# A change to a kernel

A Trainium2 kernel in raw Bass. Each change is traced through the code before it is run; then its result is given, and at the end why.

## The inputs

From the reference program:

~~~python
D_MODEL = 1024
BATCH = 1
SEQ = 2048
DEPTH = 1
D_MIX = D_MODEL
D_A = D_MIX // 4
D_B = D_MIX // 4
D_C = D_MIX // 2
A_HEADS = 4
A_HEAD_DIM = D_A // A_HEADS
SGU_CHUNK = 128
CONV_WIDTH = 31
C_HEADS = 4
C_HEAD_DIM = D_C // C_HEADS
HGRN_CHUNK = 64
LN_EPS = 1e-5
DEEPNORM_ALPHA = (2 * DEPTH) ** 0.25
DEEPNORM_BETA = (8 * DEPTH) ** -0.25
SPLIT_SIZES = (D_A, D_A, D_A, D_B, D_B, D_B, D_C, D_C, D_C, D_C)
D_IN = 3 * D_A + 3 * D_B + 4 * D_C
_first_inputs = first_inputs
_narrow_inputs = first_inputs
D_MIX_2 = D_MODEL
POOL_WINDOWS = (2, 4, 8, 16)
N_POOL_GROUPS = len(POOL_WINDOWS)
POOL_WIDTH = D_MIX_2 // 4
POOL_GROUP = POOL_WIDTH // N_POOL_GROUPS
DIFF_WIDTH = D_MIX_2 // 2
DIFF_HEAD_DIM = 64
DIFF_HEADS = DIFF_WIDTH // (2 * DIFF_HEAD_DIM)
SB_WIDTH = D_MIX_2 - POOL_WIDTH - DIFF_WIDTH
SB_HEAD_DIM = 64
SB_HEADS = SB_WIDTH // SB_HEAD_DIM
D_IN_2 = POOL_WIDTH + 3 * DIFF_WIDTH + 3 * SB_WIDTH
D_FF = -(-(8 * D_MODEL) // (3 * 256)) * 256
Q_BLOCK = 128
def setup_inputs(seed=0):
    out = dict(first_inputs(seed))
    for name, value in second_inputs(seed + 1).items():
        if name != "x":
            out[name + "_2"] = value
    return out
def setup_inputs(seed=0):
    import zlib
    import numpy as np
    out = dict(_drawn_inputs(seed))
    spreads = {}
    factors = {'lam_q2_2': 64.0, 'lam_k2_2': 64.0}
    for name, (base, spread) in spreads.items():
        noise = np.random.default_rng([zlib.crc32(name.encode()), seed]).standard_normal(out[name].shape)
        drawn = base * np.exp(spread * noise) if base else spread * noise
        out[name] = __import__('jax').numpy.asarray(drawn.astype(out[name].dtype))
    for name, factor in factors.items():
        out[name] = (out[name] * factor).astype(out[name].dtype)
    return out
~~~

## The kernel

This version passes the check below. Parts that the changes do not touch are left out, as marked.

~~~python
from contextlib import ExitStack
import concourse.bass as bass
import numpy as np
from concourse import mybir
F32 = mybir.dt.float32
F32R = mybir.dt.float32r
BF16 = mybir.dt.bfloat16
U8 = mybir.dt.uint8
ALU = mybir.AluOpType
ACT = mybir.ActivationFunctionType
AX = mybir.AxisListType
D = 1024
SUB = 512
NT = SUB // 128
# ... lines 15 to 19 left out
EPS = 1e-6
TAPS = 31
HALO = TAPS - 1
SCALE = 0.125
BIG = -1e30
LEVELS = (1, 2, 4, 8, 16, 32, 64)
PV = {}
# ... lines 27 to 33 stand in the diff
N_A, N_B, N_C, N_F = 28, 8, 20, 3 * NF
T_A, T_B, T_C, T_E, T_F = 0, 28, 36, 56, 64
N_TILES = 64 + N_F
class Step:
    def __init__(self, queue, fn, end, slot=None):
        self.queue, self.fn, self.end, self.slot = queue, fn, end, slot
# ... lines 40 to 47 left out
class Queue:
# ... lines 49 to 51 left out
    def do(self, fn, ns):
        self.now += ns
        s = Step(self, fn, self.now)
        self.items.append(s)
        return s
# ... lines 57 to 63 left out
    def wait(self, *steps):
        for s in steps:
            if s is not None:
                s.wanted = True
                self.now = max(self.now, s.end + 60)
                self.items.append((s,))
# ... lines 70 to 75 left out
    def play(self, e):
        seen = {}
        for s in self.items:
            if isinstance(s, tuple):
                s = s[0]
                sem = s.slot.sem if s.slot is not None else s.queue.sem
                if seen.get(id(sem), 0) < s.value:
                    seen[id(sem)] = s.value
                    e.wait_ge(sem, s.value)
            elif s.slot is not None:
                s.fn(e).then_inc(s.slot.sem, 16)
            elif s.wanted:
# ... lines 88 to 90 left out
def width(ap):
    return int(np.prod(ap.shape[1:]))
def volume(ap):
    return 4 * int(np.prod(ap.shape))
# ... lines 95 to 98 left out
        self.gen, self.at, self.light, self.need = gen, at, light, None
class Weaver:
    def __init__(self, pe):
        self.pe, self.lanes, self.ev = pe, [], {}
# ... lines 103 to 116 left out
    def ready(self):
# ... lines 118 to 121 left out
    def sides(self, until=None):
        now = self.pe.now
        self.budget = min(self.budget + self.share * (now - self.last), 2500.0)
        while until is None or self.pe.now < until:
            r = [ln for ln in self.ready() if ln.at <= (self.pe.now if until is None else until)
# ... lines 127 to 136 left out
    def push(self):
        r = self.ready()
# ... lines 139 to 142 left out
    def run(self, main):
        for y in main:
            if y is None:
                self.sides()
            elif isinstance(y, tuple):
# ... lines 148 to 156 left out
class Region:
    def __init__(self, halves):
        self.halves = halves
        self.ready, self.free = [()] * 4, [()] * 4
# ... lines 161 to 165 left out
def build(nc, x_t, x_n, wts, pv, rows, sgu_wt, sgu_bb, masks, pool_w, out, n_sub, dump=None):
    T = n_sub * SUB
    ctx = ExitStack()
    with ctx:
        def sem(name):
            return ctx.enter_context(nc.semaphore(name))
        pe, act, dve, pool, sp = (Queue(sem(n)) for n in ("s_pe", "s_act", "s_dve", "s_pool", "s_sp"))
        W = Weaver(pe)
        ev = W.ev
# ... lines 175 to 187 left out
        pvt = sb("pvt", [128, PV_N])
# ... lines 189 to 199 left out
        ident = pvt[:, PV["ident"]]
        def place(*sets):
            size = [sum(-(-(int(np.prod(shape[1:])) * (1 if dt == U8 else 4)) // 32) * 32 for _, shape, dt in a)
                    for a in sets]
            got = {}
            largest = size.index(max(size))
# ... lines 206 to 212 left out
        def two(name, shape, dt=F32, n=2):
            return [(f"{name}{i}", shape, dt) for i in range(n)]
        m = place([("Ub", [128, 2, 16 + SUB], F32)], two("GS", [128, SUB]))
        Ub, GS = m["Ub"], [m["GS0"], m["GS1"]]
        m = place([("R", [128, NT, D], F32)],
                  two("QS", [128, SUB], F32, 4) + two("PT", [128, 16 + SUB]))
        R = m["R"]
        QS = [m[f"QS{i}"] for i in range(4)]
        PT = [m[f"PT{i}"] for i in range(2)]
        A = sb("Z0b", [128, 2, 2, 2, SUB], F32R)
# ... lines 223 to 229 stand in the diff
                     ("BG", [128, 2, SUB], F32), ("Vb", [128, NT, 256], F32), ("UG", [128, 2, SUB], F32),
                     ("uu", [128, SUB], F32), ("uc", [128, NT, 256], F32),
                     ("gb", [128, 2, D], F32), ("JK", [128, D], F32), ("DG", [128, SUB], F32)],
                  two("KS", [128, 2048], F32R, 3) + [("DQ", [128, 4, SUB], F32R),
                   ("P0", [128, 2048], F32), ("P1", [128, 2056], F32), ("P2", [128, 2048], F32)] + two("TP", [128, SUB])
                  + two("OR", [128, NT, 128]) + [("PY", [128, SUB], F32), ("PY2", [128, 128], F32), ("DV", [128, 16, 128], F32),
                   ("gf", [128, D], F32)]
                  + two("OS", [128, SUB]) + two("AF", [128, SUB]))
        sguw, sgub, sgug, lmask, Ib, St, Hc, acc, sg, BG, Vb, UG, uu, uc, gb, JK, DG = (
# ... lines 239 to 246 stand in the diff
        bank = [ctx.enter_context(nc.psum_tensor(f"bank{i}", [128, 512], F32)) for i in range(8)]
        def dram(name, shape, dt=F32):
            return nc.dram_tensor(name, shape, dt, kind="Internal").ap()
        Yd = dram("Yd", [n_sub, 4, 128, 2, SUB])
        X1d = dram("X1d", [T, D])
        Y2d = dram("Y2d", [n_sub, 4, 128, 2, SUB])
# ... lines 253 to 260 stand in the diff
            return pe.do(lambda e: e.transpose(o, a, ident), 109)
        table = {"now": None}
        def actv(o, i, f, **kw):
            ns = 0.84 * width(i) + 190 + (91 if "accum_out" in kw else 0)
            if f not in (ACT.Copy, ACT.Square, ACT.Identity) and f != table["now"]:
                table["now"] = f
                ns += 1280
            return act.do(lambda e: e.activation(o, i, f, **kw), ns)
        def tt(o, a, b, op, q=None):
            q = q or dve
            return q.do(lambda e: e.tensor_tensor(o, a, b, op), 2.1 * width(o) + 60 if q is pool else 1.04 * width(o) + 70)
        def ts(o, a, s1, s2, op0, op1=None, **kw):
            ns = (1.04 if in_psum(a) or "accum_out" in kw else 0.8) * width(o) + 80
            if op1 is None:
                return dve.do(lambda e: e.tensor_scalar(o, a, s1, s2, op0, **kw), ns)
            return dve.do(lambda e: e.tensor_scalar(o, a, s1, s2, op0, op1, **kw), ns)
        def stt(o, a, s, b, op0, op1, **kw):
            return dve.do(lambda e: e.scalar_tensor_tensor(o, a, s, b, op0, op1, **kw), 1.04 * width(o) + 130)
        def pcol(name, j=0):
            return pvt[:, PV[name].start + j:PV[name].start + j + 1]
        def bc(ap, n, at=1):
            shape = list(ap.shape)
            return ap.unsqueeze(at).to_broadcast(shape[:at] + [n] + shape[at:])
# ... lines 284 to 290 left out
        def rstd(out_ap, var_ap, scale, eps_ap, after):
            act.wait(*after)
            a = actv(out_ap, var_ap, ACT.Sqrt, scale=scale, bias=eps_ap)
            dve.wait(a)
            return dve.do(lambda e: e.reciprocal(out_ap, out_ap), 6.3 * width(out_ap) + 70)
        raw_free = [None] * NRAW
        def fetch(i, src, stored=()):
            sp.wait(raw_free[i], *stored)
            return load(f"raw{i}", raw[i][:, :], src)
        def parts_of(src, d, hi, lo, free, q):
            act.wait(d, *free)
            a = actv(hi, src, ACT.Copy)
            q.wait(a, d, *free)
            return a, tt(lo, src, hi.bitcast(F32), ALU.subtract, q)
        def split(i, d, hi, lo, free=(), q=None):
# ... lines 306 to 328 left out
        def make(upto):
            while w_made[0] < min(upto, len(order)):
                j = w_made[0]
                used = w_used.get(j - NSLOT)
# ... lines 333 to 351 left out
        for j in range(4):
            Z[1].ready[j] = parts_of(R[:, j, :], x_in[j], Z[1].pair(j, 0), Z[1].pair(j, 1), (), dve)
            if j < 2:
                make(j + 1)
        make(NSLOT)
        ev["R read",] = tuple(x for r in Z[1].ready for x in r)
        c_pv = load("c_pv", pvt[:, :], pv)
        c_rows = load("c_rows", gb[:, :, :], rows[:, 0:2 * D].rearrange("p (a n) -> p a n", a=2))
# ... lines 360 to 372 stand in the diff
        ln_eps, rms_eps = eps_t[:, 0:1], eps_t[:, 1:2]
        sp.wait(c_zero)
        for g in range(4):
            c_poolw = sp.dma(poolw[64 * (g % 2):64 * (g % 2) + 64, g // 2, 64 * (g % 2):64 * (g % 2) + 64],
                             pool_w[g], slot("c_poolw"))
        pool.wait(c_sguw)
        c_tril = pool.do(lambda e: e.affine_select(
            sguw[:, :, :], sguw[:, :, :], [[0, 4], [1, 128]], ALU.is_ge, 0.0, base=0, channel_multiplier=-1), 600)
        act.wait(c_pv)
        actv(ident_bf[:, :], ident, ACT.Copy)
        actv(mask_bf[:, 0, :], pvt[:, PV["mask_diff"]], ACT.Copy)
        c_mask_bf = actv(mask_bf[:, 1, :], pvt[:, PV["mask_sb"]], ACT.Copy)
        lb_raw = pvt[:, PV["hgrn_lb"]]
        dve.wait(c_pv)
        a = tt(lbt[:, 0, :], lb_raw, lb_raw, ALU.subtract)
        act.wait(a)
        a = actv(lbt[:, 0, :], lbt[:, 0, :], ACT.Exp)
        dve.wait(a)
        a = dve.do(lambda e: e.reciprocal(lbt[:, 1, :], lbt[:, 0, :]), 100)
        dve.wait(a)
        a = tt(lbt[:, 1, :], lbt[:, 1, :], lbt[:, 0, :], ALU.mult)
        dve.wait(a)
        a = tt(lbt[:, 2, :], lbt[:, 1, :], lbt[:, 1, :], ALU.subtract)
        dve.wait(a)
        c_lb = ts(lbt[:, 3, :], lbt[:, 2, :], -1.0, 1.0, ALU.mult, ALU.add)
        lam_in = pvt[:, PV["lam"]].rearrange("p (a n) -> p a n", a=4)
        a = tt(lamp[:, :, :], lam_in[:, 0::2, :], lam_in[:, 1::2, :], ALU.mult)
        dve.wait(a)
        a = dve.do(lambda e: e.tensor_reduce(lamv[:, 0:2], lamp[:, :, :], AX.X, ALU.add), 200)
        act.wait(a)
        a = actv(lamv[:, 2:4], lamv[:, 0:2], ACT.Exp)
        dve.wait(a)
        a = tt(lamv[:, 4:5], lamv[:, 3:4], lamv[:, 2:3], ALU.subtract)
# ... lines 406 to 418 left out
        def fm(tile, z, o):
            j, = tile
            hi, lo = whi[j % NSLOT], wlo[j % NSLOT]
            for k in range(KB):
                c = slice(128 * k, 128 * k + 128)
                pe.wait(*z.ready[k // 2])
                mm(o, hi[:, c], z.block(k, 0), k == 0, False)
                mm(o, hi[:, c], z.block(k, 1), False, False)
                w_used[j] = mm(o, lo[:, c], z.block(k, 0), False, k == KB - 1)
# ... lines 428 to 431 left out
        def tm(tiles, z, t, o, halves=(0, 1), fresh=True):
            tsl = slice(128 * t, 128 * t + 128)
            for half in halves:
                j = tiles[half]
                hi, lo = whi[j % NSLOT], wlo[j % NSLOT]
                order = (2, 3, 0, 1) if half else (0, 1, 2, 3)
                for q in order:
                    k = 4 * half + q
                    c = slice(256 * q, 256 * q + 256)
                    pe.wait(*z.ready[k // 2])
                    mm(o, z.block(k, 0)[:, tsl], hi[:, c], k == 0 and fresh, False)
                    mm(o, z.block(k, 1)[:, tsl], hi[:, c], False, False)
                    w_used[j] = mm(o, z.block(k, 0)[:, tsl], lo[:, c], False, k == 5)
                yield
                if half == 0:
                    make(tiles[0] + NSLOT)
        def tm_pairs(expect, z, evac, late=None, need=lambda p: ()):
            tiles = take(2, expect)
            if late is not None:
                banks = []
                for p in range(2):
                    yield [next_bank()]
                    banks.append(gemm_bank())
                    for q in range(2):
                        yield from tm(tiles, z, 2 * p + q, bank[banks[p]][:, 256 * q:256 * q + 256], (0,), q == 0)
                for k in late:
                    yield k
                yield [x for r in z.ready for x in r]
            for p in range(2):
                if late is not None:
                    b = banks[p]
# ... lines 463 to 465 left out
                for q in range(2):
                    yield from tm(tiles, z, 2 * p + q, bank[b][:, 256 * q:256 * q + 256],
# ... lines 468 to 470 left out
                bank_free[b] = evac(bank[b], p, w_used[tiles[1]])
        def fm_block(expect, z, evac):
            tile = take(1, expect)
            yield [next_bank()] + [x for r in z.ready for x in r]
# ... lines 475 to 479 left out
        def split_into(z, j, src, stored=(), after=None):
            d = fetch(NW, src, stored)
# ... lines 482 to 484 left out
            z.ready[j] = split(NW, d, z.pair(j, 0), z.pair(j, 1), z.free[j])
        def split_x(s, z):
            for j in range(4):
                yield from split_into(z, j, x_t[s, j])
                yield [z.ready[j][1]]
        def to(dst, f, key, after=(), eng=None):
            def evac(b, m):
                act.wait(m, *after)
                a = actv(dst, b, f)
# ... lines 494 to 496 left out
        def phase_a(s):
# ... lines 498 to 508 left out
            for c in range(2):
                def evac(b, p, m, c=c):
                    act.wait(m, c_mask, ev.get(("o read", s - 1, 0)), ev.get(("o read", s - 1, 1)))
                    a = actv(Ib[:, 2 * p:2 * p + 2, 256 * c:256 * c + 256],
                             b[:, :].rearrange("p (a n) -> p a n", a=2), ACT.Copy)
# ... lines 514 to 516 left out
            for hp in range(2):
# ... lines 518 to 521 left out
                elif s > 0:
                    yield ("y stored", s - 1, 1)
                prev = ev.get(("y stored", s, 0) if hp else ("y stored", s - 1, 1))
                prev = prev or ()
                for j in range(2):
                    yield from blk(to(Fb[j][:, :], ACT.Sigmoid, ("f", s, hp, j), prev))
                for j in range(2):
                    yield from blk(to(Qb[j][:, :], ACT.Silu, ("q", s, hp, j), prev))
                W.add(hgrn(s, hp))
                for j in range(2):
                    yield from blk(to(Gb[j][:, :], ACT.Silu, ("g", s, hp, j), prev))
# ... lines 533 to 536 left out
                prev = ev.get(("conv y stored", s - 1)) or ()
                for j in range(2):
                    yield from blk(to(sg[:, :], ACT.Sigmoid, ("glu", s, j),
                                      tuple(prev) + (ev.get(("h", s, 0)) if j else None,)))
                    def evac(b, m, j=j):
                        dve.wait(m, ev["glu", s, j], ev.get(("halo", s - 1)), c_zero)
                        a = tt(Hc[:, j, HALO:HALO + SUB], b, sg[:, :], ALU.mult)
# ... lines 544 to 551 left out
                prev = ev.get(("sgu y stored", s - 1)) or ()
                for j in range(2):
                    yield from blk(to(UG[:, j, :], ACT.Silu, ("ag", s, j), tuple(prev)))
                def evac(b, p, m):
                    act.wait(m, *prev)
                    a = actv(Vb[:, 2 * p:2 * p + 2, :], b[:, :].rearrange("p (a n) -> p a n", a=2),
# ... lines 558 to 561 left out
                for j in range(2):
                    def evac(b, m, j=j):
                        act.wait(m, ev.get(("ug", s, 0)) if j else ev.get(("ug", s - 1, 1)))
                        a = actv(uu[:, :], b, ACT.Gelu_apprx_tanh)
                        dve.wait(a, ev["ag", s, j])
                        ev["ug", s, j] = tt(UG[:, j, :], UG[:, j, :], uu[:, :], ALU.mult)
                        return a
                    yield from blk(evac)
                W.add(sgu(s))
            assert n[0] == T_A + N_A
            z.free = [(last_used(),)] * 4
            ev["A done", s] = True
        def hgrn(s, hp):
            S4 = [b[:, :].rearrange("p (c t) -> p c t", c=NT) for b in (bank[2], bank[3])]
# ... lines 576 to 583 stand in the diff
                a = ts(Fb[j][:, :], Fb[j][:, :], lbt[:, 3, h:h + 1], lbt[:, 2, h:h + 1], ALU.mult, ALU.add)
                dve.wait(a)
# ... lines 586 to 594 stand in the diff
                ready = [None, None]
                for j in range(2):
                    yield [scored[j]]
                    dve.wait(scored[j])
                    if L == 0:
                        ready[j] = tt(Qb[j][:, :], Qb[j][:, :], Fb[j][:, :], ALU.mult)
                    else:
                        tl = tot[j].rearrange("p (n two) -> p n two", two=2)
                        nb = SUB // (2 * L)
                        qv = Qb[j][:, :].rearrange("p (n two l) -> p n two l", two=2, l=L)
                        kv = Kb[j][:, :].rearrange("p (n two l) -> p n two l", two=2, l=L)
                        tt(qv[:, :, 1, :], qv[:, :, 1, :], bc(tl[:, :, 0], L, 2), ALU.mult)
                        nt = Tb[j][:, at:at + nb]
# ... lines 608 to 629 stand in the diff
            for j in range(2):
                h = 2 * hp + j
                yield [ev["ops", j], free[j]]
                pe.wait(ev["ops", j], free[j])
                for c in range(NT):
                    t = slice(128 * c, 128 * c + 128)
                    m = tr(A[j][:, t], Kb[j][:, t])
                act.wait(m)
                ev["kT", j] = actv(Fb[j][:, :], A[j][:, :], ACT.Copy)
            for j in range(2):
                h = 2 * hp + j
                yield [ev["kT", j], ev["i", s, hp, 0], ev["i", s, hp, 1], free[2 + j]]
                pe.wait(ev["kT", j], ev["i", s, hp, 0], ev["i", s, hp, 1], free[2 + j])
                for c in range(NT):
                    t = slice(128 * c, 128 * c + 128)
                    m = mm(B[j][:, t], Fb[j][:, t], Ib[:, c, 128 * h:128 * h + 128], True, True)
                dve.wait(m)
                ev["dS", j] = m
            states = [[], []]
            for c in range(NT - 1):
                for j in range(2):
                    h = 2 * hp + j
                    t = slice(128 * c, 128 * c + 128)
                    src = St[:, h, :] if c == 0 else SS[j][:, c - 1, :]
                    dve.wait(ev["dS", j], ev.get(("St", h)) if c == 0 else states[j][-1])
# ... lines 655 to 662 stand in the diff
                    mm(A[j][:, t], Sb[j][:, t], Ib[:, c, 128 * h:128 * h + 128], True, False)
                    m = mm(A[j][:, t], Qb[j][:, t], st, False, True)
                ev["o", j] = m
                dve.wait(m)
                ev["St", h] = stt(St[:, h, :], SS[j][:, 2, :], tot[j][:, 3:4], B[j][:, 384:512], ALU.mult, ALU.add)
                free[2 + j] = ev["St", h]
# ... lines 669 to 671 left out
            for j in range(2):
                ss = cols(4)
                act.wait(ev["o", j])
                for c in range(NT):
                    a = actv(Fb[j][:, 128 * c:128 * c + 128], A[j][:, 128 * c:128 * c + 128], ACT.Square,
# ... lines 677 to 679 left out
            for j in range(2):
                rr = rstd(rs[j], rs[j], 1.0 / 128, ln_eps, (ev["ss", j],))
                dve.wait(rr, ev["o", j])
                on = Kb[j][:, :].rearrange("p (c t) -> p c t", c=NT)
                ev["on", j] = tt(on, S4[j], bc(rs[j], 128, 2), ALU.mult)
                free[j] = ev["on", j]
            stored = []
            for j in range(2):
# ... lines 688 to 690 left out
                for c in range(NT):
                    t = slice(128 * c, 128 * c + 128)
                    m = tr(B[j][:, t], Kb[j][:, t])
                dve.wait(m, ev["g", s, hp, j])
                a = stt(Qb[j][:, :], B[j][:, :], pcol("hgrn_norm_g", h), Gb[j][:, :], ALU.mult, ALU.mult)
                free[2 + j] = a
                sp.wait(a)
                e_ = 4 + h
# ... lines 699 to 705 stand in the diff
            at = [None, None]
            for j in range(2):
                dve.wait(ev["h", s, j])
                at[j] = ts(acc[:, j, :], Hc[:, j, 0:SUB], pcol("conv_w", TAPS * j), pcol("conv_b", j), ALU.mult, ALU.add)
            for k in range(1, TAPS):
                yield [at[0]]
# ... lines 712 to 716 left out
            ev["halo", s] = pool.do(lambda e: e.tensor_copy(Hc[:, :, 0:HALO], Hc[:, :, SUB:SUB + HALO]), 300)
# ... lines 718 to 722 left out
            for p in range(2):
                yield [a, ev.get(("bank6",))]
                pe.wait(a, ev.get(("bank6",)))
# ... lines 726 to 729 left out
                act.wait(m, ev.get(("uc read",)))
                ev["bank6",] = actv(uc[:, 2 * p:2 * p + 2, :], b[:, :].rearrange("p (a n) -> p a n", a=2), ACT.Copy)
                done.append(ev["bank6",])
            yield done
            for c in range(NT):
                dve.wait(done[c // 2])
                x = dve.do(lambda e, c=c: e.bn_stats(st[:, 6 * c:6 * c + 6], uc[:, c, :]), 330)
            for c in range(NT):
                dve.wait(x)
                x2 = dve.do(lambda e, c=c: e.bn_aggr(mv[:, 2 * c:2 * c + 2], st[:, 6 * c:6 * c + 6]), 75)
            yield [x2]
            rr = rstd(rs, mv.rearrange("p (c two) -> p c two", two=2)[:, :, 1], 1.0, ln_eps, (x2,))
# ... lines 742 to 746 left out
            for j in range(2):
# ... lines 748 to 752 left out
                y = actv(acc[:, j, :], b[:, :], ACT.Silu, scale=pcol("conv_ln_g", j), bias=pcol("conv_ln_b", j))
                ev["bank6",] = y
                dve.wait(y, ev["bg", s, j])
                y = tt(BG[:, j, :], BG[:, j, :], acc[:, j, :], ALU.mult)
# ... lines 757 to 762 left out
        def sgu(s):
# ... lines 764 to 767 left out
            for c in range(NT):
                dve.wait(ev["v", s, c // 2])
                x = dve.do(lambda e, c=c: e.bn_stats(st[:, 6 * c:6 * c + 6], Vb[:, c, :]), 330)
            for c in range(NT):
                dve.wait(x)
                x2 = dve.do(lambda e, c=c: e.bn_aggr(mv[:, 2 * c:2 * c + 2], st[:, 6 * c:6 * c + 6]), 75)
            yield [x2]
            rr = rstd(rs, mv.rearrange("p (c two) -> p c two", two=2)[:, :, 1], 1.0, ln_eps, (x2,))
# ... lines 776 to 780 left out
            x = tt(Vb[:, :, :], Vb[:, :, :], bc(sgug[:, 0, :], NT), ALU.mult)
            dve.wait(x)
            x = tt(Vb[:, :, :], Vb[:, :, :], bc(sgug[:, 1, :], NT), ALU.add)
            stored = []
            for j in range(2):
                yield [x, ev.get(("bank7",))]
                pe.wait(x if j == 0 else None, ev.get(("bank7",)), c_tril)
                for c in range(NT):
                    for q in range(2):
                        h = 2 * j + q
                        m = mm(b[64 * q:64 * q + 64, 128 * c:128 * c + 128], Vb[:, c, 64 * h:64 * h + 64],
# ... lines 792 to 794 left out
                y = tt(uc2[:, :].rearrange("p (c t) -> p c t", c=NT), b3, bc(sgub[:, j, :], NT), ALU.add)
                ev["bank7",] = y
                dve.wait(y)
                x = y = tt(UG[:, j, :], UG[:, j, :], uc2[:, :], ALU.mult)
# ... lines 799 to 803 left out
        def split_y(s, z, src, key, *after):
            for j in (0, 1, 3, 2):
                yield (key, s, 2 * j)
                yield (key, s, 2 * j + 1)
                yield from split_into(z, j, src[s, j].rearrange("p a n -> p (a n)"),
                                      (ev[key, s, 2 * j], ev[key, s, 2 * j + 1]), after[j % len(after)])
                ev[key, "split", s, j] = True
                yield [z.ready[j][1]]
# ... lines 812 to 820 left out
        def to_features(s, key, dg, gname, z):
            groups = [(c, (k,)) for c in ((0, 1, 2, 3),) for k in range(KB)] if dg is None else [
                (c, (k, k + 1)) for c in ((0, 1), (2, 3)) for k in range(0, KB, 2)]
            for cs, ks in groups:
                for c in cs[::2]:
                    yield (key, s, c // 2)
                ready = ev[key, s, cs[-1] // 2] + ev[key, s, cs[0] // 2]
                yield list(ready) + [next_bank()]
                b = gemm_bank()
                pe.wait(*ready)
                n = 128 * len(cs)
                for i in range(4):
                    c, k = cs[i % len(cs)], ks[i // len(cs)]
                    o, r = bank[b][:, 128 * i:128 * i + 128], R[:, c, 128 * k:128 * k + 128]
                    m = tr(o, r) if dg is None else mm(o, r, dg[:, 128 * c:128 * c + 128], True, True)
                tok = slice(128 * cs[0], 128 * cs[0] + n)
                j = ks[0] // 2
                act.wait(m, *z.free[j])
                a = [actv(z.block(k, 0)[:, tok], bank[b][:, n * i:n * i + n], ACT.Copy, scale=pcol(gname, k))
                     for i, k in enumerate(ks)]
                dve.wait(*a)
                x = [stt(z.block(k, 1)[:, tok], bank[b][:, n * i:n * i + n], pcol(gname, k),
                         z.block(k, 0)[:, tok].bitcast(F32), ALU.mult, ALU.subtract) for i, k in enumerate(ks)]
                bank_free[b] = x[-1]
                z.ready[j] = (a[-1], x[-1]) + (z.ready[j] if cs[0] else ())
                yield
            ev["src read",] = m
        def diagonals(dg, p, r2, free):
            dve.wait(*free)
            for c in (2 * p, 2 * p + 1):
                x = ts(dg[:, 128 * c:128 * c + 128], ident, r2[:, c:c + 1], None, ALU.mult)
            return x
        def phase_b(s):
# ... lines 854 to 857 left out
            def evac(b, p, m, cg):
# ... lines 859 to 861 left out
                if cg % 2:
                    dve.wait(a)
                    h = cg // 2
                    for c in (2 * p, 2 * p + 1):
                        at = 12 * c + 6 * h
                        x = dve.do(lambda e, c=c, at=at: e.bn_stats(st[:, at:at + 6], R[:, c, SUB * h:SUB * h + SUB]), 600)
# ... lines 868 to 873 left out
        def post_norm(s, p, st, x, ss, r2):
# ... lines 875 to 892 left out
            for q in range(2):
# ... lines 894 to 897 left out
                act.wait(x, ev.get(("jk",)))
# ... lines 899 to 912 left out
        def phase_c(s):
# ... lines 914 to 923 left out
            def kq(dst, e_, key):
                def evac(b, m):
# ... lines 926 to 928 left out
                    act.wait(m, *r_read, slot(f"qs{i}").last, slot(f"qv{i}").last)
                    a = actv(hi[:, :].bitcast(F32R), b, ACT.Copy)
                    dve.wait(a, slot(f"qs{i + 1}").last)
# ... lines 932 to 939 left out
            def vv(e_, both):
                def evac(b, p, m):
# ... lines 942 to 944 left out
                    act.wait(m, *r_read, slot(f"qs{i}").last, slot(f"qv{i}").last)
                    a = actv(st[:, :], b[:, :], ACT.Copy)
                    sp.wait(a)
                    sv = st[:, :].rearrange("p (a n) -> p a n", a=2)
# ... lines 949 to 956 left out
            for j in range(2):
                def evac(b, m, j=j):
                    act.wait(m, ev.get(("pool read", s - 1, j)), ev.get(("halo2", s - 1)), c_zero)
# ... lines 960 to 982 left out
        def pooling(s, r_read):
            n = 16 + SUB
            for j in range(2):
                u, t0, t1 = Ub[:, j, :], PT[0], PT[1]
                dve.wait(ev["u", s, j], *r_read, ev.get(("pool mm",)), slot("y2p").last)
# ... lines 988 to 1007 left out
                pe.wait(x, ev.get(("bank7",)), c_poolw)
# ... lines 1009 to 1024 left out
        def load_k(s, e_, half):
# ... lines 1026 to 1028 left out
            sp.wait(*k_free[i], *[x for z in range(s + 1) for x in ev["K", z, e_]], slot(f"ks{i}").last)
# ... lines 1030 to 1050 left out
        def scores(i, half, qt, n, which, ready, use):
# ... lines 1052 to 1054 left out
            for c, w in enumerate(ws):
# ... lines 1056 to 1058 left out
                pe.wait(*sc_free[b - 2], *(ready if c == 0 else ()))
# ... lines 1060 to 1067 left out
        def apply_v(src, base, n, v_ap, o_ap, ready, v_ready, after_group):
# ... lines 1069 to 1083 left out
            for gi, g in enumerate(groups):
# ... lines 1085 to 1087 left out
                pe.wait(*tp_free[x], *(ready if gi == 0 else ()))
# ... lines 1089 to 1167 left out
        def attention():
# ... lines 1169 to 1177 left out
            def get(i, what):
                if i < len(heads) and (i, what) not in kq_of and known(*heads[i], "KQ"):
                    kq_of[i, what] = (load_q(*heads[i], what[1]) if what[0] == "q" else load_k(*heads[i], what[1]))
# ... lines 1181 to 1337 left out
        def phase_f(s):
# ... lines 1339 to 1344 left out
            def down(sl):
                nonlocal t
                tiles = take(2, t)
# ... lines 1348 to 1352 left out
                for c in range(NT):
                    for h in range(2):
# ... lines 1355 to 1364 left out
                        dve.wait(m, ev["r2", c // 2], ev.get(("rd", c, h)))
# ... lines 1366 to 1374 left out
            for sl in range(NF // 2):
                for k in range(2):
                    i = (2 * sl + k) % 2
                    def ev_gate(b, m, i=i):
                        act.wait(m, ev.get(("gs read", i)), ev.get(("gs free", i)), *u_read)
                        ev["gs", i] = actv(GS[i][:, :], b, ACT.Silu)
                        return ev["gs", i]
                    def ev_up(b, m, i=i, k=k, sl=sl):
                        dve.wait(m, ev["gs", i], ev.get(("af read", i)), slot(f"af{i}").last)
# ... lines 1384 to 1399 left out
        def split_act(s, sl, k, i, x, *after):
            yield [x]
            act.wait(x, *after)
            a = actv(A[:, sl % 2, 0, k, :], AF[i][:, :], ACT.Copy)
            yield [a]
            pool.wait(a, *after)
            y = tt(A[:, sl % 2, 1, k, :], AF[i][:, :], A[:, sl % 2, 0, k, :].bitcast(F32), ALU.subtract, pool)
            ev["af read", i] = ev["af read", s, 2 * sl + k] = y
            ev["act", s, sl, k] = (a, y)
        def last_norm(s):
            for i in range(2):
                yield ("af read", s, NF - 2 + i)
            stage = [(OS[0], 0, "os0"), (OS[1], 0, "os1"), (AF[0], 0, "af0"), (AF[1], 0, "af1")]
# ... lines 1413 to 1416 left out
            for c in range(NT):
                got = []
                for h in range(2):
                    yield ("rd last", s, c, h)
                    act.wait(ev["rd", c, h], ev["gs read", h], ev.get(("gs free", h)))
                    a = actv(GS[h][:, :], R[:, c, SUB * h:SUB * h + SUB], ACT.Square,
# ... lines 1423 to 1427 left out
                x = tt(s2[:, c:c + 1], s4[:, 2 * c:2 * c + 1], s4[:, 2 * c + 1:2 * c + 2], ALU.add)
                x = rstd(r2[:, c:c + 1], s2[:, c:c + 1], 1.0 / D, rms_eps, (x,))
                for h in range(2):
                    dst, at, name = stage[(2 * c + h) % len(stage)]
                    hs = slice(SUB * h, SUB * h + SUB)
                    dve.wait(x, c_gf, slot(name).last, free.get(name), *(live["P0"] + live["P2"] if name[0] == "p" else ()))
# ... lines 1434 to 1439 left out
        def program():
            for s in range(n_sub):
                if s == 0 and n_sub > 1:
                    W.add(split_x(1, Z[0]), True)
                if s > 0:
                    W.add(split_y(s - 1, Z[1], Yd, "Y", ("A done", 0) if s == 1 else ("C done", s - 2)), True)
# ... lines 1446 to 1477 left out
        elif dump is None:
            W.run(program())
            W.drain()
        elif dump == "Y2":
# ... lines 1482 to 1487 left out
        elif dump == "X1":
# ... lines 1489 to 1502 left out
def layout(i):
    import numpy as np
    c = np.ascontiguousarray
# ... lines 1506 to 1522 left out
    u, dq, dk, dv, sq, sk, sv = (0, 256, 768, 1280, 1792, 2048, 2304)
# ... lines 1524 to 1527 left out
    t += tm(w2, sv)
# ... lines 1529 to 1536 left out
    wts = c(np.stack(t))
    assert wts.shape == (N_TILES, 128, 1024)
    pv = np.zeros((128, PV_N), np.float32)
    def put(name, v):
        pv[:, PV[name]] = v
    def col(v):
        return v.reshape(-1, 128).T
    put("conv_w", i["conv_w"][0].reshape(TAPS, 2, 128).transpose(2, 1, 0).reshape(128, 2 * TAPS))
    put("conv_b", col(i["conv_b"][0]))
    put("conv_ln_g", col(i["conv_ln_g"][0]))
    put("conv_ln_b", col(i["conv_ln_b"][0]))
    put("hgrn_norm_g", col(i["hgrn_norm_g"][0]))
    put("hgrn_lb", col(i["hgrn_lb"][0]))
    put("norm1_g", col(i["norm1_g_2"][0]))
    put("norm2_g", col(i["norm2_g_2"][0]))
    put("pool_scale", col(i["pool_scale_2"][0]))
    put("diff_g", col(i["diff_norm_g_2"][0]))
    put("sb_g", col(np.concatenate([i["sb_norm_g_2"][0]] * 2)))
# ... lines 1555 to 1560 stand in the diff
    put("inv_w", 1.0 / win)
    put("inv_cnt", (1.0 / np.minimum(np.arange(16) + 1, win[:, :, None])).reshape(128, 32))
    def row(v):
        return np.broadcast_to(v, (128, v.shape[-1]))
    rows = c(np.concatenate([row(i[n]) for n in ("post_ln_g", "post_ln_b")] + [row(i["final_norm_g_2"])]
# ... lines 1566 to 1574 stand in the diff
    import numpy as _np
    import concourse.bacc as _bacc
    from concourse import mybir as _mybir
    from concourse.bass_utils import run_bass_kernel_spmd as _run
    nc = _bacc.Bacc("TRN2", target_bir_lowering=False, num_devices=1, dynamic_dma_scratch_size=1024)
    ins = layout({k: _np.asarray(v) for k, v in inputs.items()})
# ... lines 1581 to 1585 left out
    out = nc.dram_tensor("out_0_dram", (n, d), _mybir.dt.float32, kind="ExternalOutput").ap()
# ... lines 1587 to 1589 left out
~~~

## The check

Each version is built for the chip and then run in the instruction-level simulator with its race detector on. The run must end, and the outputs must be finite and agree with the reference within bounds. A version can fail by a data race, a semaphore race, a deadlock, NaN or inf, wrong values, a read of memory that it has not written, or a refusal by the build. The simulator fills memory that was never written with NaN and refuses most reads of bytes that still belong to an earlier tile.

## Change 1, to the kernel above

~~~diff
--- before.py
+++ after.py
@@ -27,7 +27,7 @@
 _at = 0
 for _n, _w in (("conv_w", 2 * TAPS), ("conv_b", 2), ("conv_ln_g", 2), ("conv_ln_b", 2), ("hgrn_norm_g", 4),
                ("hgrn_lb", 4), ("norm1_g", 8), ("norm2_g", 8), ("pool_scale", 2), ("diff_g", 1), ("sb_g", 1),
-               ("lam", 256), ("ident", 128), ("mask_diff", 128), ("mask_sb", 128), ("inv_w", 2), ("inv_cnt", 32)):
+               ("lam", 256), ("ident", 128), ("ident32", 32), ("mask_diff", 128), ("mask_sb", 128), ("inv_w", 2), ("inv_cnt", 32)):
     PV[_n] = slice(_at, _at + _w)
     _at += _w
 PV_N = _at
@@ -223,7 +223,7 @@
         Z = [Region([sb("Z0a", [128, 2, 2, 2, SUB], F32R), A]),
              Region([sb("Z1a", [128, 2, 2, 2, SUB], F32R), sb("Z1b", [128, 2, 2, 2, SUB], F32R)])]
         m = place([("sguw", [128, 4, 128], F32), ("sgub", [128, 2, 128], F32), ("sgug", [128, 2, 256], F32),
-                   ("lmask", [128, 7, 128], U8)]
+                   ("lmask", [128, 5, 32], U8)] + two("Cb", [128, NT, 32])
                   + [x for n in ("Fb", "Kb", "Qb", "Gb", "Sb", "Tb") for x in two(n, [128, SUB])]
                   + [("Ib", [128, NT, SUB], F32), ("St", [128, 4, 128], F32)] + two("SS", [128, 3, 128])
                   + [("Hc", [128, 2, HALO + SUB], F32), ("acc", [128, 2, SUB], F32), ("sg", [128, SUB], F32),
@@ -239,8 +239,8 @@
             m[n] for n in ("sguw", "sgub", "sgug", "lmask", "Ib", "St", "Hc", "acc", "sg", "BG", "Vb", "UG", "uu",
                            "uc", "gb", "JK", "DG"))
         uc2 = uu
-        Fb, Kb, Qb, Gb, Sb, Tb, SS, TP, OR, OS, AF = (
-            [m[f"{n}{i}"] for i in range(2)] for n in ("Fb", "Kb", "Qb", "Gb", "Sb", "Tb", "SS", "TP", "OR",
+        Fb, Kb, Qb, Gb, Sb, Cb, Tb, SS, TP, OR, OS, AF = (
+            [m[f"{n}{i}"] for i in range(2)] for n in ("Fb", "Kb", "Qb", "Gb", "Sb", "Cb", "Tb", "SS", "TP", "OR",
                                                        "OS", "AF"))
         KS = [m[f"KS{i}"] for i in range(3)]
         P0, P1, P2, DQ, DV, PY, PY2, gf = (m[n] for n in ("P0", "P1", "P2", "DQ", "DV", "PY", "PY2", "gf"))
@@ -253,8 +253,8 @@
         Kd = dram("Kd", [6, 2, 128, T])
         Qd = dram("Qd", [6, 64, 2, 2, T])
         Vd = dram("Vd", [6, 128, T // 128, 128])
-        def mm(o, a, b, start, stop):
-            n, w = width(b), width(a)
+        def mm(o, a, b, start, stop, tiles=1):
+            n, w = width(b) / tiles, width(a) / tiles
             ns = 0.42 * (max(n, 2 * w) if b.dtype == F32R else 4 * max(n, w) if b.dtype == F32 else n) + 2
             return pe.do(lambda e: e.matmul(o, a, b, start=start, stop=stop, skip_group_check=True), ns)
         def tr(o, a):
@@ -360,13 +360,14 @@
         c_sgug = load("c_sgug", sgug[:, :, :], rows[:, 3 * D:3 * D + 512].rearrange("p (a n) -> p a n", a=2))
         c_sguw = load("c_sguw", sguw[:, :, :], sgu_wt)
         c_sgub = load("c_sgub", sgub[:, :, :], sgu_bb)
-        mask_in = Ib[:, :, :].rearrange("p a n -> p (a n)")[:, 0:7 * 128].rearrange("p (a n) -> p a n", a=7)
+        mask_in = Ib[:, :, :].rearrange("p a n -> p (a n)")[:, 0:5 * 32].rearrange("p (a n) -> p a n", a=5)
         a = load("c_mask", mask_in, masks)
         act.wait(a)
         c_mask = actv(lmask[:, :, :], mask_in, ACT.Copy)
         pool.do(lambda e: e.memset(eps_t[:, 0:1], LN_EPS), 200)
         pool.do(lambda e: e.memset(eps_t[:, 1:2], EPS), 200)
         pool.do(lambda e: e.memset(St[:, :, :], 0.0), 200)
+        c_sb = [pool.do(lambda e, j=j: e.memset(Sb[j][:, :], 0.0), 300) for j in range(2)]
         pool.do(lambda e: e.memset(poolw[:, :, :], 0.0), 200)
         pool.do(lambda e: e.memset(Ub[:, :, 0:16], 0.0), 200)
         c_zero = pool.do(lambda e: e.memset(Hc[:, :, 0:HALO], 0.0), 200)
@@ -576,8 +577,18 @@
             A = [bank[2], bank[3]]
             B = [bank[4], bank[5]]
             free = ev.get(("hgrn banks",), [None] * 4)
-            id4 = bc(ident, NT)
-            scored = [None, None]
+            id4 = bc(pvt[:, PV["ident32"]], NT)
+            scored, spread = [None, None], ev.get(("spread",), [None, None])
+            def score(j, L):
+                for c in range(NT):
+                    if L <= 16:
+                        pairs = [(32 * g, 32 * g, 32) for g in range(4)]
+                    else:
+                        pairs = [(0, 32, 32), (64, 96, 32)] if L == 32 else [(0, 64, 64)]
+                    for ks, qs, w in pairs:
+                        ks0, qs0 = 128 * c + ks, 128 * c + qs
+                        scored[j] = mm(A[j][ks:ks + w, w * c:w * c + w], Kb[j][:, ks0:ks0 + w], Qb[j][:, qs0:qs0 + w],
+                                       True, True, 2 if L <= 16 else 1)
             for j in range(2):
                 h = 2 * hp + j
                 dve.wait(ev["f", s, hp, j], c_lb)
@@ -586,9 +597,7 @@
                 ev["k", j] = ts(Kb[j][:, :], Fb[j][:, :], -1.0, 1.0, ALU.mult, ALU.add)
                 yield [ev["k", j], ev["q", s, hp, j], free[j]]
                 pe.wait(ev["k", j], ev["q", s, hp, j], free[j])
-                for c in range(NT):
-                    t = slice(128 * c, 128 * c + 128)
-                    scored[j] = mm(A[j][:, t], Kb[j][:, t], Qb[j][:, t], True, True)
+                score(j, 0)
             tot = [Fb[0][:, :], Fb[1][:, :]]
             at = 0
             for L in (0,) + LEVELS:
@@ -608,22 +617,32 @@
                         tt(nt, tl[:, :, 0], tl[:, :, 1], ALU.mult)
                         ready[j] = tt(kv[:, :, 0, :], kv[:, :, 0, :], bc(tl[:, :, 1], L, 2), ALU.mult)
                         tot[j] = nt
+                    cv = Cb[j][:, :, :]
+                    sc = A[j][:, 0:128].rearrange("p (c t) -> p c t", c=NT)
+                    sv = Sb[j][:, :].rearrange("p (c t) -> p c t", c=NT)
                     if L == 0:
-                        merged = tt(Sb[j][:, :].rearrange("p (c t) -> p c t", c=NT), S4[j], id4, ALU.mult)
+                        dve.wait(spread[j], c_pv)
+                        merged = tt(cv, sc, id4, ALU.mult)
+                    elif L <= 16:
+                        msk = bc(lmask[:, LEVELS.index(L), :], NT)
+                        dve.wait(c_mask)
+                        merged = dve.do(lambda e, cv=cv, msk=msk, sc=sc: e.copy_predicated(cv, msk, sc), 210)
                     else:
-                        lv = LEVELS.index(L)
-                        msk = bc(lmask[:, lv, :], NT)
-                        sv = Sb[j][:, :].rearrange("p (c t) -> p c t", c=NT)
-                        dve.wait(c_mask)
-                        merged = dve.do(lambda e, sv=sv, msk=msk, j=j: e.copy_predicated(sv, msk, S4[j]), 710)
+                        act.wait(scored[j], c_sb[j])
+                        for r in ((0, 64) if L == 32 else (0,)):
+                            src = A[j][r:r + L, 0:NT * L].rearrange("p (c t) -> p c t", c=NT)
+                            merged = actv(sv[r:r + L, :, r + L:r + 2 * L], src, ACT.Copy)
+                    if L == 16:
+                        dve.wait(merged, c_sb[j])
+                        for g in range(0, 128, 32):
+                            spread[j] = dve.do(lambda e, g=g, sv=sv, cv=cv: e.tensor_copy(
+                                sv[g:g + 32, :, g:g + 32], cv[g:g + 32, :, :]), 200)
                     free[j] = merged
-                    ev["ops", j], ev["S", j] = ready[j], merged
+                    ev["ops", j], ev["S", j] = ready[j], (merged, spread[j])
                     if L < 64:
                         yield [ready[j], merged]
                         pe.wait(ready[j], merged)
-                        for c in range(NT):
-                            t = slice(128 * c, 128 * c + 128)
-                            scored[j] = mm(A[j][:, t], Kb[j][:, t], Qb[j][:, t], True, True)
+                        score(j, 2 * L if L else 1)
                 if L:
                     at += SUB // (2 * L)
             yield ("i", s, hp, 1)
@@ -655,8 +674,8 @@
                     states[j].append(stt(SS[j][:, c, :], src, tot[j][:, c:c + 1], B[j][:, t], ALU.mult, ALU.add))
             for j in range(2):
                 h = 2 * hp + j
-                yield [ev["S", j], ev["kT", j], ev.get(("St", h)), *states[j]]
-                pe.wait(ev["S", j], ev["kT", j], ev.get(("St", h)), *states[j])
+                yield [*ev["S", j], ev["kT", j], ev.get(("St", h)), *states[j]]
+                pe.wait(*ev["S", j], ev["kT", j], ev.get(("St", h)), *states[j])
                 for c in range(NT):
                     t = slice(128 * c, 128 * c + 128)
                     st = St[:, h, :] if c == 0 else SS[j][:, c - 1, :]
@@ -699,7 +718,7 @@
                 stored.append(load(f"yc{j}", Yd[s, e_ // 2, :, e_ % 2, :], Qb[j][:, :]))
                 stored.append(a)
                 ev["Y", s, e_] = stored[-2]
-            ev["hgrn banks",] = free
+            ev["hgrn banks",], ev["spread",] = free, spread
             ev["y stored", s, hp] = tuple(stored)
         def conv(s):
             b = bank[6]
@@ -1555,6 +1574,7 @@
     put("lam", np.concatenate([i[n][0] for n in ("lam_q1_2", "lam_k1_2", "lam_q2_2", "lam_k2_2")])[None])
     r = np.arange(128)
     put("ident", np.eye(128))
+    put("ident32", r[:, None] % 32 == r[None, :32])
     put("mask_diff", np.where(r[None] <= r[:, None], 0.0, BIG))
     put("mask_sb", np.where(r[None] < r[:, None], 0.0, BIG))
     win = np.array([[2, 8], [4, 16]])[r // 64]
@@ -1566,9 +1586,9 @@
                             + [row(i[n]) for n in ("sgu_ln_g", "sgu_ln_b")], axis=1))
     sgu_wt = c(i["sgu_w"][0].transpose(2, 0, 1))
     sgu_bb = c(np.repeat(i["sgu_b"][0], 64, axis=0).reshape(2, 128, 128).transpose(1, 0, 2))
-    s_, t_ = r[:, None], r[None]
+    s_, t_ = r[:, None] % 32, r[None, :32]
     masks = np.stack([(s_ // (2 * L) == t_ // (2 * L)) & (s_ % (2 * L) < L) & (t_ % (2 * L) >= L)
-                      for L in LEVELS], axis=1).astype(np.float32)
+                      for L in LEVELS[:5]], axis=1).astype(np.float32)
     return {"x_t": x_t, "x_n": c(x), "wts": wts, "pv": pv, "rows": rows, "sgu_wt": sgu_wt, "sgu_bb": sgu_bb,
             "masks": c(masks), "pool_w": c(i["pool_w_2"][0])}
 def kernel(**inputs):
~~~

### Trace

1. Hunks in order.
   - `PV` gains `ident32`, 32 columns, so `PV_N` and `pvt` grow.
   - `lmask` goes from `[128, 7, 128]` to `[128, 5, 32]` U8, and `Cb0`/`Cb1` `[128, NT, 32]` join the first `place` set. The unpacking list gains `Cb`.
   - `mm` gains `tiles`, used only for the time estimate.
   - The mask load shrinks to 160 columns of `Ib`. `c_sb` memsets `Sb`.
   - `hgrn` gets `score`, writing sub-blocks of banks 2 and 3. The first score loop is replaced.
   - The merge is split: `Cb` on DVE for L up to 16, a four-block `spread` into `Sb`, ACT copies for L = 32 and 64.
   - `ev["S", j]` becomes a pair, and `ev["spread",]` carries over between calls.
   - The host side adds `ident32` and smaller masks.

2. Space. The first set was 87168 bytes per partition by the padded sums. `lmask` drops from 896 to 160 and `Cb` adds 2 × 512, so it becomes 87456. The second set sums to 88608 (`KS` 24576, `DQ` 8192, `P0` to `P2` 24608, `TP` 4096, `OR` 4096, `PY` 2048, `PY2` 512, `DV` 8192, `gf` 4096, `OS` 4096, `AF` 4096). `size.index(max(size))` therefore still picks the second set, whose size is unchanged. Net growth is `pvt`, 128 bytes. The whole-kernel total cannot be formed from the printed lines.

3. Offsets after `lmask` and `Cb` move by up to 448 bytes in the first set. Does the second set destroy the zeros in `Sb` between calls? The placing lines 206 to 212 and parts of `program` are left out. `St`, `Hc`'s halo, `sguw` and `lmask` already live in that set across every `s`, and `Sb` lies between them. The printed lines show no second-set buffer used before the last `hgrn`. No printed line gives a fault here.

4. Host data. `r[:, None] % 32 == r[None, :32]` is (128, 32) and fits `ident32`. `s_` is (128, 1) and `t_` is (1, 32), so stacking five levels gives (128, 5, 32), matching `mask_in` with `a=5`. Blocks of 2L up to 32 divide 32, so taking both indices modulo 32 preserves each mask inside its diagonal block.

5. `score` indices. For L ≤ 16, c = 0, g = 0: output `A[0:32, 0:32]`, keys and queries 0 to 31. For c = 2, g = 1: `A[32:64, 64:96]`, columns 288 to 319. For c = 3, g = 3: `A[96:128, 96:128]`, columns 480 to 511. Together these fill `A[j][:, 0:128]` on all partitions, exactly what `sc` reads. L = 32 fills rows 0 to 31 and 64 to 95, columns 0 to 127. L = 64 fills rows 0 to 63, columns 0 to 255. Each ACT source reads exactly such a block, so no unwritten PSUM is touched.

6. Are the small outputs legal? Contraction is over all 128 partitions and M is 32 or 64; output starts are 0, 32, 64 and 96. The Trainium skill's page on TensorE states that the output's start partition picks the column tile and allows those four starts. Row tile is the same for all, so the hazard between different row tiles does not arise. Every matmul has `start=True, stop=True` and none accumulates; a later clear of written-bits in a quadrant removes no data.

7. Level order by hand. Raw scores are taken by L = 0. Then `score(j, 2 * L if L else 1)` issues L = 1, 2, 4, 8, 16, 32 and 64 after the corresponding update of `Qb` and `Kb`. At L = 16 the call is `score(j, 32)`, which pairs keys 0 to 31 with queries 32 to 63, and 64 to 95 with 96 to 127. The old mask for 32 selects exactly those two rectangles. For 64 the rectangle is keys 0 to 63, queries 64 to 127. ACT destinations `sv[r:r + L, :, r + L:r + 2 * L]` are the same rectangles. Values agree with the old merge.

8. Are all other elements of `Sb` defined? `c_sb` zeroes the whole tile; spread fills four diagonal blocks, ACT the rectangles. Lower blocks stay zero for every call. DVE has `dve.wait(merged, c_sb[j])` and ACT has `act.wait(scored[j], c_sb[j])`, so both writers follow the memset.

9. `Cb` chain. At L = 0 the multiply writes all 128 elements before any predicated copy. Two DVE writers in succession need more than queue order; between levels `pe.wait(ready[j], merged)` precedes the next score and `dve.wait(scored[j])` follows it, so each copy sees its predecessor complete. At L = 16 the spread reads `Cb` after an explicit wait on `merged`. The next call's first write waits on `spread[j]`, held in `ev["spread",]`. On the first call it is `None`, which `wait` skips.

10. Could `Sb` be overwritten while the prior call's output matmuls read it? The new writers wait on a `scored[j]` of the new call, issued on PE after those matmuls. The skill's TensorE page says matmuls complete in program order, so that increment covers the earlier reads.

11. DVE's spread and ACT's L = 32 copies are not ordered against each other. Do they overlap? Spread writes rows 0 to 31 at columns 0 to 31 of each chunk; ACT writes those rows at columns 32 to 63. Rows 64 to 95: columns 64 to 95 against 96 to 127. L = 64 takes rows 0 to 63, columns 64 to 127, against diagonal columns 0 to 63. No byte is shared. The copies read `Cb` on one side and PSUM on the other.

12. PSUM bank hazards. At L = 32 ACT reads bank 2 + j after `scored[j]`; PE writes it again only after `merged`, the last of the two ACT copies. At L = 64 `free[j] = merged`, and the transposes into `A[j]` wait `free[j]`. DVE's last read of the bank in the level loop, at L = 16, is `merged` too, waited by PE before `score(j, 32)`; spread reads SBUF only. DVE and ACT never read one bank together here.

13. Final consumption. `pe.wait(*ev["S", j], ...)` takes the ACT step at L = 64 and the last spread. The earlier ACT copies precede that step on ACT, which the skill calls strict FIFO; L = 32 is additionally waited by PE. `spread[j]` is the last of four DVE copies, also FIFO. Removing DVE's final merge loses no ordering for `tot` or `Kb`: `ev["ops", j]` still names `ready[j]`, and `dve.wait(ev["dS", j])` follows PE's wait on it.

14. Operand legality: all new APs start at partition multiples of 32, with equal input and output starts. `copy_predicated` keeps a U8 mask, fp32 PSUM data and fp32 SBUF output, one PSUM input. `c_pv` and `c_mask` are both waited before `ident32` and `lmask` are read.

15. Weighing: nothing found fails on every schedule. The riskiest access is the unordered pair of ACT and spread writes into `Sb`, closed by the disjoint slices `sv[g:g + 32, :, g:g + 32]` and `sv[r:r + L, :, r + L:r + 2 * L]`. The remaining doubt is the moved offsets, whose placing lines are left out. The forecast is a pass.

Verdict before the run: it passes the check (chance of passing: 82 in 100).

### Result

The version passed the check.

## Why change 1 passed

A near version failed with a data race:

~~~text
RaceCondition: Serialization hazard (Pool instruction with Q7 core 2 reading SBUF partitions 32-47 then Pool instruction with Q7 core 0 reading SBUF partitions 32-47): the earlier instruction is Pool instruction #27 and engine Pool is only synchronized with Pool instructions through #25 when the current instruction issues; two Q7 cores both reading, or both writing, the same 16 SBUF partitions at the same time can corrupt data and hang the Pool engine (seen on trn2 hardware). Make the Pool engine wait for the earlier instruction's completion before it issues the current one.
Earlier instruction:
[cut]
~~~

From that version to this one:

~~~diff
--- before.py
+++ after.py
@@ -634,8 +634,8 @@
                             merged = actv(sv[r:r + L, :, r + L:r + 2 * L], src, ACT.Copy)
                     if L == 16:
-                        pool.wait(merged, c_sb[j])
+                        dve.wait(merged, c_sb[j])
                         for g in range(0, 128, 32):
-                            spread[j] = pool.do(lambda e, g=g, sv=sv, cv=cv: e.tensor_copy(
-                                sv[g:g + 32, :, g:g + 32], cv[g:g + 32, :, :]), 350)
+                            spread[j] = dve.do(lambda e, g=g, sv=sv, cv=cv: e.tensor_copy(
+                                sv[g:g + 32, :, g:g + 32], cv[g:g + 32, :, :]), 200)
                     free[j] = merged
                     ev["ops", j], ev["S", j] = ready[j], (merged, spread[j])
~~~

The place that breaks most easily is the spread of four 32-partition blocks from `Cb` into `Sb`, whose copies start at partitions 0, 32, 64 and 96. This version issues them on DVE, after `dve.wait(merged, c_sb[j])`. The near version differs only there: `pool.wait` and `pool.do`, with a time estimate of 350 instead of 200.

In a Pool compute instruction the cores count from the operand's start partition, so a copy with g = 32 gives partitions 32-47 to core 0. A Pool instruction that starts at 0 and spans all partitions gives them to core 2. The message names exactly that: core 2 reading 32-47 in Pool instruction #27, then core 0 reading 32-47, with Pool synchronised only through #25.

The later instruction is likely the g = 32 copy. The earlier cannot be the g = 0 copy, whose 32 partitions use only cores 0 and 1; it is likely a full-width Pool read, but the message as cut does not name it. `pool.wait(merged, c_sb[j])` waits for the merge and the memset, not for such a read.

The deciding rule is the message's: two cores may not both read, or both write, the same 16 partitions at once. On DVE there are no such cores. The order that remains is supplied by the wait on `merged` and `c_sb[j]` before the copies, and `pe.wait(*ev["S", j], ...)` after them.

The trace in hindsight. The forecast was right. Steps 9 and 13 give the order that this version needs: the DVE wait before the spread and PE's wait on both writers of `Sb`. The near version waits for the same steps, on Pool, so these waits do not tell the two versions apart; the engine does. No step asked what the choice of engine for copies starting at 32, 64 and 96 protects, which is where the near version failed; step 15 put the greatest risk in the ACT and spread slices instead.

Step 3 is false in "move by up to 448 bytes": `lmask` loses 736 bytes and the two `Cb` tiles add 1024, so in listed order later buffers move by 288. Step 14 is too wide in "equal input and output starts": that holds for the DVE and ACT instructions, but the matmuls in `score` read operands that start at partition 0 and write outputs that also start at 32, 64 and 96, which step 6 had found legal.

Steps 3 and 15 rest on left-out placing lines. The result settles that doubt for the simulator only; the chip was not run.

To carry over. When small copies that start at partitions 32, 64 or 96 are given to an engine, check whether it is Pool and whether an earlier Pool instruction with another start partition, not waited for, reads the same 16 partitions that the copy reads, or writes the same 16 that it writes, from a different core.
